# A change to a kernel

A Trainium2 kernel in Tile for eight cores. Each change is traced through the code before it is run; then its result is given, and at the end why.

## The inputs

From the reference program:

~~~python
D_MODEL = 2048
BATCH = 1
SEQ = 256
DEPTH = 2
HEAD_DIM = 64
N_Q_HEADS = 16
N_KV_HEADS = 4
Q_PER_KV = N_Q_HEADS // N_KV_HEADS
ATTN_WIDTH = N_Q_HEADS * HEAD_DIM
KV_WIDTH = N_KV_HEADS * HEAD_DIM
WINDOW = 128
BLOCK = 128
ROPE_THETA = 10000.0
SGU_GROUPS = 8
SGU_GROUP_DIM = 128
SGU_WIDTH = SGU_GROUPS * SGU_GROUP_DIM
CHUNK = 128
N_BRANCHES = 2
D_FF = ((-(-8 * D_MODEL // 3) + 255) // 256) * 256
IN_WIDTH = ATTN_WIDTH + 2 * KV_WIDTH + 2 * SGU_WIDTH + N_BRANCHES * D_MODEL
EPS = 1e-6
kernel_name = "hybrid_gated_swa_sgu_block"
_drawn_inputs = setup_float32
def setup_float32(seed: int = 0) -> dict:
    key = jax.random.key(0)
    ks = jax.random.split(key, 17)
    D = D_MODEL
    def nrm(k, shape, scale):
        return jax.random.normal(k, shape, jnp.float32) * scale
    return {
        "x": nrm(ks[0], (BATCH, SEQ, D), 1.0),
        "mix_norm": 1.0 + nrm(ks[1], (DEPTH, D), 0.02),
        "w_in": nrm(ks[2], (DEPTH, D, IN_WIDTH), D ** -0.5),
        "q_norm": 1.0 + nrm(ks[3], (DEPTH, HEAD_DIM), 0.02),
        "k_norm": 1.0 + nrm(ks[4], (DEPTH, HEAD_DIM), 0.02),
        "sinks": nrm(ks[5], (DEPTH, N_Q_HEADS), 0.5),
        "sgu_ln_g": 1.0 + nrm(ks[6], (DEPTH, SGU_WIDTH), 0.02),
        "sgu_ln_b": nrm(ks[7], (DEPTH, SGU_WIDTH), 0.02),
        "w_spatial": nrm(ks[8], (DEPTH, SGU_GROUPS, CHUNK, CHUNK), 0.5 * CHUNK ** -0.5),
        "b_spatial": 1.0 + nrm(ks[9], (DEPTH, SGU_GROUPS, CHUNK), 0.02),
        "w_attn_branch": nrm(ks[10], (DEPTH, ATTN_WIDTH, D), ATTN_WIDTH ** -0.5),
        "w_sgu_branch": nrm(ks[11], (DEPTH, SGU_WIDTH, D), SGU_WIDTH ** -0.5),
        "w_out": nrm(ks[12], (DEPTH, D, D), D ** -0.5),
        "ffn_norm": 1.0 + nrm(ks[13], (DEPTH, D), 0.02),
        "w_gate": nrm(ks[14], (DEPTH, D, D_FF), D ** -0.5),
        "w_up": nrm(ks[15], (DEPTH, D, D_FF), D ** -0.5),
        "w_down": nrm(ks[16], (DEPTH, D_FF, D), D_FF ** -0.5),
    }
def setup_float32(seed=0):
    import zlib
    import numpy as np
    out = dict(_drawn_inputs(seed))
    spreads = {}
    factors = {'mix_norm': 4.044,
     'q_norm': 8.0,
     'k_norm': 8.0,
     'sinks': 197.044,
     'sgu_ln_g': 24.456,
     'sgu_ln_b': 24.146,
     'b_spatial': 5.525,
     'ffn_norm': 10.292}
    for name, (base, spread) in spreads.items():
        noise = np.random.default_rng([zlib.crc32(name.encode()), seed]).standard_normal(out[name].shape)
        drawn = base * np.exp(spread * noise) if base else spread * noise
        out[name] = __import__('jax').numpy.asarray(drawn.astype(out[name].dtype))
    for name, factor in factors.items():
        out[name] = (out[name] * factor).astype(out[name].dtype)
    return out
def setup_inputs():
    return {k: jnp.asarray(v).astype(jnp.bfloat16) for k, v in setup_float32(0).items()}
~~~

## The kernel

This version passes the check below.

~~~python
import math
import re
import numpy as np
import ml_dtypes
import concourse.bass as bass
from concourse import mybir
A3 = ("core_a", "core_b", "hbm")
BF = mybir.dt.bfloat16
F32 = mybir.dt.float32
I32 = mybir.dt.int32
U16 = mybir.dt.uint16
ALU = mybir.AluOpType
AF = mybir.ActivationFunctionType
AX = mybir.AxisListType
EPS = 1e-6
ALL = [list(range(8))]
GELU_C = math.sqrt(0.044715)
GELU_K = math.sqrt(2.0 / math.pi)
FFCH = ((0, 384), (384, 320))
def input_shard_spec():
    return {
        "sgu_ln_g": (None, A3),
        "sgu_ln_b": (None, A3),
        "w_spatial": (None, A3, None, None),
        "b_spatial": (None, A3, None),
        "sinks": (None, A3),
        "ffn_norm": (None, A3),
        "w_attn_branch": (None, None, A3),
        "w_sgu_branch": (None, None, A3),
        "w_out": (None, None, A3),
        "w_gate": (None, None, A3),
        "w_up": (None, None, A3),
        "w_down": (None, A3, None),
    }
def _tables():
    pos = np.arange(256, dtype=np.float32)
    inv = np.power(np.float32(10000.0), -np.arange(0, 64, 2, dtype=np.float32) / np.float32(64)).astype(np.float32)
    ang = pos[:, None] * inv[None, :]
    c, s = np.cos(ang), np.sin(ang)
    cos = np.concatenate([c, c], axis=1).astype(np.float32)
    sin = np.concatenate([-s, s], axis=1).astype(np.float32)
    q = np.arange(128)[:, None]
    k = np.arange(128)[None, :]
    cur = np.where(k <= q, 0.0, -1e30)
    prev = np.where(k > q, 0.0, -1e30)
    rope = 8.0 * np.concatenate([cos.reshape(2, 128, 64), sin.reshape(2, 128, 64)], axis=2).astype(np.float32)
    rope = np.ascontiguousarray(rope.transpose(1, 0, 2)).reshape(128, 256).view(ml_dtypes.bfloat16)
    bf = ml_dtypes.bfloat16
    return np.concatenate([np.eye(128).astype(bf), rope, prev.astype(bf), cur.astype(bf)], axis=1)
def kernel(tc, ins, outs):
    nc = tc.nc
    out = outs[0]
    consts_d = nc.inline_tensor(_tables().view(np.uint16), name="c_tables")
    V, S, G, T = nc.vector, nc.scalar, nc.gpsimd, nc.tensor
    SYNC = mybir.DependencyInfo(mybir.DependencyClass.Sync, mybir.DependencyReason.DATA)
    with tc.sbuf_pool(name="wp", bufs=1) as wp, tc.sbuf_pool(name="cp", bufs=1) as cp, \
            tc.sbuf_pool(name="xp", bufs=1) as xp, tc.sbuf_pool(name="sp", bufs=1) as sp, \
            tc.sbuf_pool(name="s2", bufs=1) as sq2, \
            tc.psum_pool(name="pb", bufs=4) as pb, tc.psum_pool(name="pt", bufs=4) as pt:
        pid = nc.sync.partition_id()
        pidg = nc.gpsimd.partition_id()
        chain = []
        pace = [3.5]
        def wload(o, i):
            d = nc.sync.dma_start(out=o, in_=i)
            shape = i.shape
            us = 2.0 * float(np.prod(shape)) / 333e3 * (2 if shape[-1] < 256 else 1)
            ahead = 0.0
            for e, t in reversed(chain):
                ahead += t
                if ahead >= pace[0]:
                    tc.add_manual_dep(d.ins, e.ins.name, SYNC, reason="pace")
                    break
            chain.append((d, us))
            return d
        mhalf = cp.tile([128, 3], F32, name="mhalf")
        G.memset(mhalf[:], -0.5)
        consts = cp.tile([128, 896], U16, name="consts")
        S.dma_start(out=consts[:, 0:128], in_=consts_d[:, 0:128])
        g0r = cp.tile([16, 128], BF, name="g0r")
        S.dma_start(out=g0r[:], in_=ins["mix_norm"][0, :].rearrange("(t p) -> t p", p=128))
        gcr = cp.tile([6, 128], BF, name="gcr")
        xt = []
        for h in range(2):
            t = xp.tile([128, 2048], BF, name=f"xt{h}")
            wload(t[:], ins["x"][0, 128 * h:128 * h + 128, :])
            xt.append(t)
        ident = consts[:, 0:128].bitcast(BF)
        rope = consts[:, 128:640].bitcast(F32).rearrange("p (h c) -> p h c", h=2)
        mask_b = consts[:, 640:896].bitcast(BF)
        mask_a = consts[:, 768:896].bitcast(BF)
        def bload(src, shape, name, q=G):
            n = int(np.prod(shape))
            t = cp.tile([128, n], BF, name=name)
            q.dma_start(out=t[:], in_=src.partition_broadcast(128))
            if len(shape) == 1:
                return t
            return [t[:, i * shape[1]:(i + 1) * shape[1]] for i in range(shape[0])]
        qw = bload(ins["q_norm"][:, :].flatten(), (2, 64), "qw")
        kw = bload(ins["k_norm"][:, :].flatten(), (2, 64), "kw")
        lg, lb, snk = [], [], []
        w_sp = cp.tile([128, 2, 128], BF, name="w_sp")
        bs = cp.tile([128, 2], BF, name="bs")
        def load_tables():
            nc.sync.dma_start(out=consts[:, 128:640], in_=consts_d[:, 128:640])
        def load_small():
            snk.extend(bload(ins["sinks"][:, :].flatten(), (2, 2), "snk", nc.sync))
            nc.sync.dma_start(out=w_sp[:], in_=ins["w_spatial"][:, 0].rearrange("l i j -> i l j"))
            lg.extend(bload(ins["sgu_ln_g"][:, :].flatten(), (2, 128), "lg", nc.sync))
            lb.extend(bload(ins["sgu_ln_b"][:, :].flatten(), (2, 128), "lb", nc.sync))
            nc.sync.dma_start(out=gcr[0:4, :], in_=ins["ffn_norm"][:, :].rearrange("l (t p) -> (l t) p", p=128))
            nc.sync.dma_start(out=gcr[4:6, :], in_=ins["mix_norm"][1, bass.ds(pid * 256, 256)].rearrange("(t p) -> t p", p=128))
            nc.sync.dma_start(out=bs[:], in_=ins["b_spatial"][:, 0, :].rearrange("l i -> i l"))
        wd5 = wp.tile([128, 2048], BF, name="wd_5")
        V.memset(wd5[64:128, :], 0.0)
        hTt = [sp.tile([128, 6, 128], BF, name=f"hT{h}") for h in range(2)]
        for h in range(2):
            V.memset(hTt[h][64:128, 5, :], 0.0)
        wsT = []
        W = {}
        def load_mix(l):
            wi = ins["w_in"][l].rearrange("(t p) c -> p t c", p=128)
            w1 = [wp.tile([128, 8, 512], BF, name=f"w1_{kh}") for kh in range(2)]
            qkv = ((0, 128, pid * 128), (128, 64, (pid // 2) * 64 + 1024), (192, 64, (pid // 2) * 64 + 1280))
            uv = ((256, 128, pid * 128 + 1536), (384, 128, pid * 128 + 2560))
            for part in (qkv, uv):
                for q in range(4):
                    for c, n, src in part:
                        wload(w1[q // 2][:, 4 * (q % 2):4 * (q % 2) + 4, c:c + n], wi[:, 4 * q:4 * q + 4, bass.ds(src, n)])
                    if l == 0 and part is qkv and q == 0:
                        load_tables()
                    if l == 0 and part is uv and q == 0:
                        load_small()
                if l == 0 and part is qkv:
                    nc.sync.dma_start(out=consts[:, 640:896], in_=consts_d[:, 640:896])
            wg = []
            for kh in range(2):
                t = wp.tile([128, 8, 512], BF, name=f"wg_{kh}")
                for q in range(4):
                    kq, kd = slice(8 * kh + 2 * q, 8 * kh + 2 * q + 2), slice(2 * q, 2 * q + 2)
                    wload(t[:, kd, 0:256], wi[:, kq, bass.ds(pid * 256 + 3584, 256)])
                    wload(t[:, kd, 256:512], wi[:, kq, bass.ds(pid * 256 + 5632, 256)])
                wg.append(t)
            wa = wp.tile([128, 8, 256], BF, name="wa")
            for q in range(3):
                ks = slice(3 * q, min(3 * q + 3, 8))
                wload(wa[:, ks], ins["w_attn_branch"][l].rearrange("(t p) c -> p t c", p=128)[:, ks])
            ws = wp.tile([128, 8, 256], BF, name="ws")
            for q in range(3):
                ks = slice(3 * q, min(3 * q + 3, 8))
                wload(ws[:, ks], ins["w_sgu_branch"][l].rearrange("(t p) c -> p t c", p=128)[:, ks])
            wo = []
            wov = ins["w_out"][l].rearrange("(t p) c -> p t c", p=128)
            for kh in range(2):
                t = wp.tile([128, 8, 256], BF, name=f"wo_{kh}")
                for q in range(3):
                    k0, k1 = 3 * q, min(3 * q + 3, 8)
                    wload(t[:, k0:k1], wov[:, 8 * kh + k0:8 * kh + k1, :])
                wo.append(t)
            W[l] = dict(w1=w1, wg=wg, wa=wa, ws=ws, wo=wo)
        def load_gu(l):
            wgt, wup = [], []
            gv = ins["w_gate"][l].rearrange("(t p) c -> p t c", p=128)
            uv = ins["w_up"][l].rearrange("(t p) c -> p t c", p=128)
            for q in range(4):
                t = wp.tile([128, 4, 704], BF, name=f"wgt_{q}")
                u = wp.tile([128, 4, 704], BF, name=f"wup_{q}")
                for z in range(4):
                    wload(t[:, z], gv[:, 4 * q + z, :])
                    wload(u[:, z], uv[:, 4 * q + z, :])
                wgt.append(t)
                wup.append(u)
            W[l].update(wgt=wgt, wup=wup)
        def load_down(l):
            wd = [wp.tile([128, 2048], BF, name=f"wd_{q}") for q in range(5)] + [wd5]
            for z in range(2):
                for q in range(6):
                    n = 128 if q < 5 else 64
                    zs = slice(1024 * z, 1024 * z + 1024)
                    wload(wd[q][0:n, zs], ins["w_down"][l, 128 * q:128 * q + n, zs])
            W[l].update(wd=wd)
        def rms(ssq, tag):
            m = sp.tile([128, 1], F32, name="m_" + tag)
            G.tensor_scalar(m[:], ssq, 1.0 / 2048.0, EPS, ALU.mult, ALU.add)
            r = sp.tile([128, 1], F32, name="r_" + tag)
            G.tensor_tensor(r[:], m[:], mhalf[:, 0:1], ALU.pow)
            return m, r
        e1s = [xp.tile([128, 2, 128], BF, name=f"e1s{h}") for h in range(2)]
        e1d = [xp.tile([128, 8, 2, 128], BF, name=f"e1d{h}") for h in range(2)]
        e2s = [xp.tile([128, 2, 128], BF, name=f"e2s{h}") for h in range(2)]
        e2d = [xp.tile([128, 8, 2, 128], BF, name=f"e2d{h}") for h in range(2)]
        e3s = [xp.tile([128, 264], BF, name=f"e3s{h}") for h in range(2)]
        e3d = [xp.tile([128, 8, 264], BF, name=f"e3d{h}") for h in range(2)]
        e4s = xt
        e4d = e1d
        e5s = [xp.tile([128, 264], BF, name=f"e5s{h}") for h in range(2)]
        e5d = [xp.tile([128, 8, 264], BF, name=f"e5d{h}") for h in range(2)]
        shared = [t[:].bitcast(U16) if t.shape[-1] == 264 else t[:] for d in (e1d, e2d, e3d, e5d) for t in d]
        with tc.collective(replica_groups=ALL, shared_outs=shared, sems=28) as cc:
            sems = list(cc.sems)
            for h in range(2):
                G.memset(e3s[h][:], 0.0)
                G.memset(e5s[h][:], 0.0)
            g0p = pt.tile([128, 16], BF, name="ptr")
            T.transpose(g0p[:], g0r[:], ident[0:16, 0:16])
            g0 = cp.tile([128, 16], F32, name="g0")
            V.tensor_copy(g0[:], g0p[:])
            x_own = []
            mr0 = []
            load_mix(0)
            pace[0] = 2.2
            load_gu(0)
            load_down(0)
            ssq0 = []
            for h in range(2):
                sq = e2d[h][:].rearrange("p r a f -> p (r a f)")
                ssq = sp.tile([128, 1], F32, name=f"ssq0{h}")
                S.activation(sq, xt[h][:], AF.Square, accum_out=ssq[:])
                ssq0.append(ssq)
                t = xp.tile([128, 256], F32, name=f"xown{h}")
                G.tensor_copy(t[:], xt[h][:, bass.ds(pidg * 256, 256)])
                x_own.append(t)
            for h in range(2):
                for q in range(4):
                    p = pt.tile([128, 4, 128], BF, name="ptr")
                    for j in range(4):
                        k = 4 * q + j
                        T.transpose(p[:, j, :], xt[h][:, 128 * k:128 * k + 128], ident)
                    if h and q > 1:
                        for j in range(4):
                            S.activation(e5d[h][:, (4 * q + j) // 2, 128 * (j % 2):128 * (j % 2) + 128], p[:, j, :], AF.Copy,
                                         scale=g0[:, 4 * q + j:4 * q + j + 1])
                        continue
                    V.tensor_tensor(e5d[h][:, 2 * q:2 * q + 2, 0:256].rearrange("p a (b c) -> p a b c", b=2), p[:].rearrange("p (a b) c -> p a b c", a=2),
                                    g0[:, 4 * q:4 * q + 4].rearrange("p (a b) -> p a b", a=2).unsqueeze(3).broadcast_to([128, 2, 2, 128]), ALU.mult)
            nsnk, CT, ST, bsf = [], [], [], []
            gcol = cp.tile([128, 6], F32, name="gcol")
            tril = cp.tile([128, 128], BF, name="tril")
            bsft = cp.tile([128, 2], F32, name="bsft")
            def small_consts(l):
                if l == 0:
                    G.tensor_copy(bsft[:], bs[:])
                t = cp.tile([128, 2], F32, name=f"nsnk{l}")
                G.tensor_scalar(t[:], snk[l], -1.0, None, ALU.mult)
                nsnk.append(t)
                bsf.append(bsft[:, l:l + 1])
            def rope_tables(l):
                cl, sl = [], []
                for h in range(2):
                    ct = cp.tile([128, 3, 64], F32, name=f"ct{h}")
                    st = cp.tile([128, 3, 64], F32, name=f"st{h}")
                    for j0, n, w in ((0, 2, qw[l]), (2, 1, kw[l])):
                        bc = lambda a: a.unsqueeze(1).broadcast_to([128, n, a.shape[-1]])
                        G.tensor_tensor(ct[:, j0:j0 + n, :], bc(rope[:, h, 0:64]), bc(w), ALU.mult)
                        G.tensor_tensor(st[:, j0:j0 + n, 0:32], bc(rope[:, h, 64:96]), bc(w[:, 32:64]), ALU.mult)
                        G.tensor_tensor(st[:, j0:j0 + n, 32:64], bc(rope[:, h, 96:128]), bc(w[:, 0:32]), ALU.mult)
                    cl.append(ct)
                    sl.append(st)
                CT.append(cl)
                ST.append(sl)
            def spatial_mask(l):
                wm = sp.tile([128, 128], BF, name="wspm")
                if l == 0:
                    G.tensor_scalar(tril[:], mask_a, -1.0, None, ALU.is_ge)
                G.tensor_tensor(wm[:], w_sp[:, l, :], tril[:], ALU.mult)
                return wm
            def spatial(l, wm):
                p = pt.tile([128, 128], BF, name="ptr")
                T.transpose(p[:], wm[:], ident)
                t = cp.tile([128, 128], BF, name=f"wsT{l}")
                S.activation(t[:], p[:], AF.Copy)
                wsT.append(t)
            def exchange(dst, src, h, **kw):
                recv = sems.pop(0)
                inc = cc.remote_dma_broadcast_einops(dst, src, remote_sem=recv, **kw)
                cc.wait_inc(recv, inc, acquire=[dst])
            def norm_columns():
                p = pt.tile([128, 6], BF, name="ptr")
                T.transpose(p[:], gcr[:], ident[0:6, 0:6])
                V.tensor_copy(gcol[:], p[:])
            def x_ready(h, j0, es, ed, add):
                xg = sp.tile([128, 256], BF, name=f"xgn{h}")
                V.tensor_tensor(xg[:], x_own[h][:], add, ALU.add)
                sq = sp.tile([128, 256], BF, name="sqn")
                S.activation(sq[:], xg[:], AF.Square, accum_out=es[h][:, 256:258].bitcast(F32))
                V.tensor_tensor(x_own[h][:], x_own[h][:], add, ALU.add)
                yield
                p = pt.tile([128, 2, 128], BF, name="ptr")
                for j in range(2):
                    T.transpose(p[:, j, :], xg[:, 128 * j:128 * j + 128], ident)
                V.tensor_tensor(es[h][:, 0:256].rearrange("p (a b) -> p a b", a=2), p[:],
                                gcol[:, j0:j0 + 2].unsqueeze(2).broadcast_to([128, 2, 128]), ALU.mult)
                exchange(ed[h][:].bitcast(U16), es[h][:].bitcast(U16), h, repeat="R p f -> S p R f")
            def norm_stat(ed, h, tag):
                s = sp.tile([128, 1], F32, name="ss_" + tag)
                v = ed[h][:, :, 256:258].bitcast(F32).rearrange("p a b -> p (a b)")
                V.tensor_reduce(s[:], v, AX.X, ALU.add)
                return rms(s[:], tag)
            st = {}
            def xk(h, k):
                return e5d[h][:, k // 2, 128 * (k % 2):128 * (k % 2) + 128]
            def s1(l, h):
                w = W[l]["w1"]
                p = pb.tile([128, 256], F32, name="pbig")
                d = st[l, h] = dict(p=p)
                for k in range(16):
                    T.matmul(p[:], lhsT=xk(h, k), rhs=w[k // 8][:, k % 8, 0:256], start=k == 0, stop=k == 15)
                    if k % 4 == 3:
                        yield
                    if k == 7:
                        m, r = mr0[h] if l == 0 else norm_stat(e5d, h, f"a{h}")
                        d["r"] = r
                        sq = d["sq"] = sp.tile([128, 3, 65], F32, name=f"sqk{h}")
                        G.tensor_scalar(sq[:, :, 64], m[:].broadcast_to([128, 3]), 64.0 * EPS, None, ALU.mult)
                        d["rc"] = sp.tile([128, 1], F32, name=f"rc{h}")
                        G.tensor_scalar(d["rc"][:], r[:], GELU_C, None, ALU.mult)
                        d["hr"] = sp.tile([128, 1], F32, name=f"hr{h}")
                        G.tensor_scalar(d["hr"][:], r[:], 0.5, None, ALU.mult)
            def s1z(l, h):
                w = W[l]["w1"]
                p = pb.tile([128, 256], F32, name="pbig")
                st[l, h]["pz"] = p
                for k in range(16):
                    T.matmul(p[:], lhsT=xk(h, k), rhs=w[k // 8][:, k % 8, 256:512], start=k == 0, stop=k == 15)
                    if k % 4 == 3:
                        yield
            def sgu(l, h):
                d = st[l, h]
                p, r = d["pz"], d["r"]
                c2 = sp.tile([128, 256], F32, name=f"c2{h}")
                S.activation(c2[:], p[:], AF.Square, scale=d["rc"][:])
                z = sp.tile([128, 256], F32, name=f"z{h}")
                S.activation(z[:], p[:], AF.Copy, scale=r[:])
                yield
                V.scalar_tensor_tensor(c2[:], c2[:], 1.0, z[:], ALU.add, ALU.mult)
                S.activation(c2[:], c2[:], AF.Tanh, scale=GELU_K)
                yield
                gl = sp.tile([128, 256], F32, name=f"gl{h}")
                V.scalar_tensor_tensor(gl[:, 128:256], c2[:, 128:256], 1.0, z[:, 128:256], ALU.add, ALU.mult)
                bn = sp.tile([128, 6], F32, name=f"bn{h}")
                V.bn_stats(bn[:], gl[:, 128:256])
                mv = sp.tile([128, 2], F32, name=f"mv{h}")
                V.bn_aggr(mv[:], bn[:])
                lr = sp.tile([128, 1], F32, name=f"lr{h}")
                G.tensor_scalar(lr[:], mv[:, 1:2], 4.0 * EPS, None, ALU.add)
                G.tensor_tensor(lr[:], lr[:], mhalf[:, 0:1], ALU.pow)
                vc = gl[:, 128:256]
                V.scalar_tensor_tensor(vc, gl[:, 128:256], mv[:, 0:1], lg[l], ALU.subtract, ALU.mult)
                V.scalar_tensor_tensor(gl[:, 0:128], c2[:, 0:128], 1.0, z[:, 0:128], ALU.add, ALU.mult)
                yield
                vn = sp.tile([128, 128], BF, name=f"vn{h}")
                V.scalar_tensor_tensor(vn[:], vc, lr[:], lb[l], ALU.mult, ALU.add)
                sps = pt.tile([128, 128], F32, name="ptr")
                T.matmul(sps[:], lhsT=wsT[l][:], rhs=vn[:], start=True, stop=True)
                yield
                so = sp.tile([128, 128], BF, name=f"so{h}")
                V.scalar_tensor_tensor(so[:], sps[:], bsf[l], gl[:, 0:128], ALU.add, ALU.mult)
                tq = pt.tile([128, 128], BF, name="ptr")
                T.transpose(tq[:], so[:], ident)
                S.activation(e1s[h][:, 1, :], tq[:], AF.Copy, scale=0.5)
                exchange(e1d[h][:, :, 1, :], e1s[h][:, 1, :], h, repeat="R p f -> S p R f")
            def attn(l, h):
                d = st[l, h]
                p, r, sq = d["p"], d["r"], d["sq"]
                ct, sn = CT[l][h], ST[l][h]
                nb = 1 + h
                nk = 128 * nb
                S.activation(sq[:, :, 0:64], p[:, 0:192].rearrange("p (a b) -> p a b", a=3), AF.Square)
                ss = sp.tile([128, 3], F32, name=f"ssk{h}")
                V.tensor_reduce(ss[:], sq[:], AX.X, ALU.add)
                rs = sp.tile([128, 3], F32, name=f"rs{h}")
                G.tensor_tensor(rs[:, 2:3], ss[:, 2:3], mhalf[:, 0:1], ALU.pow)
                G.tensor_tensor(rs[:, 0:2], ss[:, 0:2], mhalf[:, 0:2], ALU.pow)
                rp = sp.tile([128, 2], F32, name=f"rp{h}")
                G.tensor_scalar(rp[:], rs[:, 0:2], 0.125, None, ALU.mult)
                rn = sp.tile([128, 2], F32, name=f"rn{h}")
                G.tensor_scalar(rn[:], rs[:, 0:2], -0.125, None, ALU.mult)
                pq = p[:, 0:192].rearrange("p (a b) -> p a b", a=3)
                qa = sp.tile([128, 3, 64], F32, name=f"qa{h}")
                V.tensor_tensor(qa[:], pq, ct[:], ALU.mult)
                qb = sp.tile([128, 3, 64], F32, name=f"qb{h}")
                V.tensor_tensor(qb[:, :, 0:32], pq[:, :, 32:64], sn[:, :, 0:32], ALU.mult)
                V.tensor_tensor(qb[:, :, 32:64], pq[:, :, 0:32], sn[:, :, 32:64], ALU.mult)
                yield
                V.tensor_tensor(qa[:, 2, :], qa[:, 2, :], qb[:, 2, :], ALU.add)
                qr = sp.tile([128, 3, 64], BF, name=f"qr{h}")
                V.tensor_tensor(qr[:, 0:2, :], qa[:, 0:2, :], qb[:, 0:2, :], ALU.add)
                yield
                S.activation(qr[:, 2, :], qa[:, 2, :], AF.Copy, scale=rs[:, 2:3])
                yield
                v = sp.tile([128, 64], BF, name=f"vt{h}")
                S.activation(v[:], p[:, 192:256], AF.Copy, scale=r[:])
                d["v"] = v
                yield
                tp = pt.tile([128, 3, 128], BF, name="ptr")
                for j in range(3):
                    T.transpose(tp[0:64, j, :], qr[:, j, :], ident)
                qk = sp.tile([64, 3, 128], BF, name=f"qkT{h}")
                V.tensor_copy(qk[:], tp[0:64])
                d["qk"] = qk
                sc = pt.tile([128, 2, nk], F32, name="ptr")
                T.matmul(sc[:], lhsT=ident, rhs=(mask_a, mask_b)[h].unsqueeze(1).broadcast_to([128, 2, nk]),
                         start=True, stop=False, skip_group_check=True)
                yield
                for hd in range(2):
                    for b in range(nb):
                        T.matmul(sc[:, hd, 128 * b:128 * b + 128], lhsT=qk[:, hd, :],
                                 rhs=st[l, h - nb + 1 + b]["qk"][:, 2, :],
                                 start=False, stop=True, skip_group_check=True)
                mx = sp.tile([128, 2], F32, name=f"mx{h}")
                V.tensor_reduce(mx[:], sc[:], AX.X, ALU.max)
                nm = sp.tile([128, 2], F32, name=f"nm{h}")
                V.tensor_tensor(nm[:], mx[:], rn[:], ALU.mult)
                yield
                V.tensor_tensor(nm[:], nm[:], nsnk[l][:], ALU.min)
                pr = sp.tile([128, 2, nk], BF, name=f"pr{h}")
                den = sp.tile([128, 2], F32, name=f"den{h}")
                es = sp.tile([128, 2], F32, name=f"es{h}")
                for hd in range(2):
                    S.activation(pr[:, hd, :], sc[:, hd, :], AF.Exp, bias=nm[:, hd:hd + 1], scale=rp[:, hd:hd + 1],
                                 accum_out=den[:, hd:hd + 1])
                V.tensor_tensor(es[:], nm[:], nsnk[l][:], ALU.subtract)
                S.activation(es[:], es[:], AF.Exp)
                yield
                V.tensor_tensor(den[:], den[:], es[:], ALU.add)
                V.reciprocal(den[:], den[:])
                for hd in range(2):
                    V.tensor_scalar(pr[:, hd, :], pr[:, hd, :], den[:, hd:hd + 1], None, ALU.mult)
                yield
                tp = pt.tile([128, 2, nk], BF, name="ptr")
                for hd in range(2):
                    for b in range(nb):
                        T.transpose(tp[:, hd, 128 * b:128 * b + 128], pr[:, hd, 128 * b:128 * b + 128], ident)
                pT = sp.tile([128, 2, nk], BF, name=f"pT{h}")
                V.tensor_copy(pT[:], tp[:])
                yield
                op = pt.tile([128, 128], F32, name="ptr")
                for hd in range(2):
                    for b in range(nb):
                        T.matmul(op[64 * hd:64 * hd + 64, :], lhsT=st[l, h - nb + 1 + b]["v"][:],
                                 rhs=pT[:, hd, 128 * b:128 * b + 128], start=b == 0, stop=b == nb - 1)
                V.tensor_copy(e1s[h][:, 0, :], op[:])
                exchange(e1d[h][:, :, 0, :], e1s[h][:, 0, :], h, repeat="R p f -> S p R f")
            def gates(l, h):
                w = W[l]["wg"]
                p = pb.tile([128, 512], F32, name="pbig")
                for k in range(16):
                    T.matmul(p[:], lhsT=xk(h, k), rhs=w[k // 8][:, k % 8, :], start=k == 0, stop=k == 15)
                    if k % 2 == 1 and k < 15:
                        yield
                t = sp.tile([128, 512], F32, name=f"tg{h}")
                S.activation(t[:], p[:], AF.Tanh, scale=st[l, h]["hr"][:])
                st[l, h]["tg"] = t
            def s2(l, h):
                w, tg = W[l], st[l, h]["tg"]
                mg = sp.tile([128, 2, 256], BF, name=f"mg{h}")
                for j in range(2):
                    p = pt.tile([128, 256], F32, name="ptr")
                    for k in range(8):
                        T.matmul(p[:], lhsT=e1d[h][:, k, j, :],
                                 rhs=w[("wa", "ws")[j]][:, k, :], start=k == 0, stop=k == 7)
                    if j == 0:
                        yield
                    V.scalar_tensor_tensor(mg[:, j, :], tg[:, 256 * j:256 * j + 256], 1.0, p[:], ALU.add, ALU.mult)
                yield
                tp = pt.tile([128, 2, 128], F32, name="ptr")
                for i in range(2):
                    for j in range(2):
                        T.matmul(tp[:, i, :], lhsT=mg[:, j, 128 * i:128 * i + 128], rhs=ident, start=j == 0, stop=j == 1)
                S.activation(e2s[h][:], tp[:], AF.Copy, scale=0.5)
                exchange(e2d[h][:], e2s[h][:], h, repeat="R p a f -> S p R a f")
            def s3(l, h):
                w = W[l]
                p = pt.tile([128, 256], F32, name="ptr")
                for k in range(16):
                    T.matmul(p[:], lhsT=e2d[h][:, k // 2, k % 2, :], rhs=w["wo"][k // 8][:, k % 8, :],
                             start=k == 0, stop=k == 15)
                yield
                yield from x_ready(h, 2 * l, e3s, e3d, p[:])
            def s4(l, h):
                w = W[l]
                t6 = hTt[h]
                hbs = []
                def flip(i):
                    c0, n = FFCH[i]
                    k0, nf = c0 // 128, n // 128
                    hb = hbs[i]
                    tp = pt.tile([128, 3, 128], BF, name="ptr")
                    for j in range(nf):
                        T.transpose(tp[:, j, :], hb[:, 128 * j:128 * j + 128], ident)
                    if n % 128:
                        T.transpose(tp[0:64, nf, :], hb[:, 128 * nf:128 * nf + 64], ident)
                    S.activation(t6[:, k0:k0 + nf, :], tp[:, 0:nf, :], AF.Copy)
                    if n % 128:
                        V.tensor_copy(t6[0:64, k0 + nf, :], tp[0:64, nf, :])
                outer = l == h == 0
                order = [(i, k, k + 2) for k in range(0, 12, 2) for i in range(2)] + [(i, k, k + 2) for i in range(2) for k in (12, 14)] if outer else [(0, 0, 16), (1, 0, 16)]
                ps = {}
                for i, k0, k1 in order:
                    c0, n = FFCH[i]
                    if i not in ps:
                        ps[i] = [pt.tile([128, n], F32, name="ptr") if (l, h, i) == (0, 1, 0) else pb.tile([128, n], F32, name="pbig")
                                 for _ in range(2)]
                    for k in range(k0, k1):
                        for p, nm in zip(ps[i], ("wgt", "wup")):
                            T.matmul(p[:], lhsT=e3d[h][:, k // 2, 128 * (k % 2):128 * (k % 2) + 128],
                                     rhs=w[nm][k // 4][:, k % 4, c0:c0 + n], start=k == 0, stop=k == 15)
                        if i == 0 and k == 7:
                            _, r = norm_stat(e3d, h, f"f{h}")
                            hr = sp.tile([128, 1], F32, name=f"fr{h}")
                            G.tensor_scalar(hr[:], r[:], 0.5, None, ALU.mult)
                            hr2 = sp.tile([128, 1], F32, name=f"fr2{h}")
                            G.tensor_tensor(hr2[:], hr[:], r[:], ALU.mult)
                        if i == 1 and k == (13 if outer else 11):
                            flip(0)
                        if k % 2 == 1 and k < 15:
                            yield
                    if k1 == 16:
                        t = sq2.tile([128, 384], F32, name="fft")[:, 0:n]
                        S.activation(t, ps[i][0][:], AF.Tanh, scale=hr[:])
                        V.scalar_tensor_tensor(t, t, 1.0, ps[i][0][:], ALU.add, ALU.mult)
                        hb = sq2.tile([128, n], BF, name=f"ffh{h}{c0}")
                        V.scalar_tensor_tensor(hb[:], t, hr2[:], ps[i][1][:], ALU.mult, ALU.mult)
                        hbs.append(hb)
                        yield
                flip(1)
            e4f = e4d[1][:].rearrange("p r a f -> p (r a f)")
            piece = {1: (0, 1024), 2: (1024, 1536), 3: (1536, 2048)}
            def slots(flat, c):
                a, b = piece[c]
                return flat[:, a:b].rearrange("p (s f) -> p s f", s=8)
            xres = e5d[1][:].rearrange("p r f -> p (r f)")[:, 0:2048]
            def residual():
                G.memset(xres, 0.0)
                G.tensor_copy(xres[:, bass.ds(pidg * 256, 256)], x_own[1][:])
            def s5(l, h):
                w, hT = W[l], hTt[h]
                last = l == 1 and h == 1
                ps = {}
                order = [(c, z) for c in range(4) for z in range(2)]
                if last or h == 0:
                    order = [(0, 0), (1, 0), (2, 0), (0, 1), (1, 1), (2, 1), (3, 0), (3, 1)]
                for c, half in order:
                    cs = slice(512 * c, 512 * c + 512)
                    if half == 0:
                        ps[c] = pb.tile([128, 512], F32, name="pbig")
                        if last:
                            T.matmul(ps[c][:], lhsT=ident, rhs=xres[:, cs], start=True, stop=False)
                    p = ps[c]
                    for k in range(3 * half, 3 * half + 3):
                        T.matmul(p[:], lhsT=hT[:, k, :], rhs=w["wd"][k][:, cs], start=k == 0 and not last, stop=k == 5)
                    if half:
                        o = e4s[h][:, cs]
                        if c % 2 or (l == 0 and h == 1 and c == 0):
                            S.activation(o, p[:], AF.Copy)
                        else:
                            V.tensor_copy(o, p[:])
                        if last and c:
                            exchange(slots(e4f, c), slots(e4s[h], c), h, rearrange="R p S c -> S p R c")
                    if (c, half) != (3, 1):
                        yield
                if not last:
                    exchange(e4d[h][:].rearrange("p r a f -> p r (a f)"), e4s[h][:].rearrange("p (s c) -> p s c", s=8), h,
                             rearrange="R p S c -> S p R c")
            def s6(l, h):
                o = e2s[h][:].rearrange("p a b -> p (a b)")
                g = e2d[h][:].rearrange("p r a f -> p r (a f)")
                od = out[0, 128 * h:128 * h + 128, :].rearrange("p (r f) -> p r f", r=8)
                def send(a, b):
                    exchange(g[:, :, a:b], o[:, a:b], h, repeat="R p f -> S p R f")
                    nc.sync.dma_start(out=od[:, :, a:b], in_=g[:, :, a:b])
                if l == 1 and h == 0:
                    p = sp.tile([128, 256], F32, name="c20")
                    V.tensor_reduce(p[:], e4d[h][:].rearrange("p r a f -> p (a f) r"), AX.X, ALU.add)
                    V.tensor_tensor(o, x_own[h][:], p[:], ALU.add)
                    send(0, 256)
                elif l == 1:
                    p = pt.tile([128, 256], F32, name="ptr")
                    for c in (1, 2, 3):
                        a, b = 64 * c if c > 1 else 0, 64 * c + 64
                        src = slots(e4f, c)
                        for k in range(8):
                            T.matmul(p[:, a:b], lhsT=ident, rhs=src[:, k], start=k == 0, stop=k == 7)
                        V.tensor_copy(o[:, a:b], p[:, a:b])
                        gf = e2d[h][:].rearrange("p r a f -> p (r a f)")
                        exchange(slots(gf, c), o[:, a:b], h, repeat="R p f -> S p R f")
                        a, b = piece[c]
                        nc.sync.dma_start(out=out[0, 128:256, a:b], in_=gf[:, a:b])
                        if c < 3:
                            yield
                else:
                    p = pt.tile([128, 256], F32, name="ptr")
                    for k in range(8):
                        T.matmul(p[:], lhsT=ident, rhs=e4d[h][:, k].rearrange("p a f -> p (a f)"), start=k == 0, stop=k == 7)
                    yield
                    yield from x_ready(h, 4, e5s, e5d, p[:])
                yield
            rope_tables(0)
            for h in range(2):
                mr0.append(rms(ssq0[h][:], f"x{h}"))
            kinds = dict(S1=s1, SZ=s1z, AT=attn, SG=sgu, G=gates, S2=s2, S3=s3, S4=s4, S5=s5, S6=s6)
            live = {}
            def warm(n):
                p = pt.tile([128, 512], F32, name="ptr")
                for _ in range(n):
                    T.matmul(p[:], lhsT=ident, rhs=xt[0][:, 0:512], start=True, stop=True)
            def go(plan):
                for tok in plan.split():
                    if tok[0] == "D":
                        warm(int(tok[1:]))
                        continue
                    kind, l, h, n = re.fullmatch(r"(S\d|SZ|AT|SG|G)([01])([AB])(\d*)", tok).groups()
                    key = kind, int(l), "AB".index(h)
                    if key not in live:
                        live[key] = kinds[kind](*key[1:])
                    for _ in range(int(n) if n else 99):
                        if next(live[key], "end") == "end":
                            break
            E = mybir.EngineType
            with tc.manual_schedule(engines={E.PE, E.DVE, E.Activation, E.Pool}):
                go("S10A1 S10B1 S10A1 S10B1 S10A1 S10B1 S10A AT0A2 S10B AT0B1 SZ0A1 SZ0B1 AT0A2 AT0B1 AT0A1")
                small_consts(0)
                go("AT0A1 AT0B2 AT0B1 SZ0A1 AT0A1 AT0B1")
                wm = spatial_mask(0)
                go("SZ0B1 AT0A1")
                spatial(0, wm)
                go("AT0B1 SZ0A1 AT0A1 SZ0B1 AT0A AT0B1 SZ0A SG0A1 SZ0B SG0A1 D2 AT0B1 SG0B1 SG0A1 D2 AT0B G0A3 SG0B1 SG0A1 G0A2 SG0A SG0B1 G0A2"
                   " SG0B1 G0A S20A1 SG0B G0B1 S20A1 G0B2 S20A")
                norm_columns()
                go("G0B S20B1 S30A2 S30A S20B1 S20B S40A4 S30B2 S40A2 S30B S40A4")
                rope_tables(1)
                small_consts(1)
                go("S40A2 S40B3 S40A2 S40B3")
                pace[0] = 2.4
                load_mix(1)
                go("S40A2 S50A1 S40B1 S40A S50A S40B5 S60A2 S40B1 S60A")
                wm = spatial_mask(1)
                go("S40B3 S50B1 S11A S40B AT1A2")
                pace[0] = 2.0
                load_gu(1)
                spatial(1, wm)
                go("SZ1A AT1A2 SG1A1 AT1A1 SG1A1 S50B1 AT1A1 G1A2 AT1A1 SG1A1 S50B1 G1A1 AT1A1 S50B1 SG1A1 AT1A1 G1A2 SG1A AT1A S50B2 G1A S21A2 S50B1 S21A S50B")
                pace[0] = 1.9
                load_down(1)
                go("S31A2 S60B1 S31A S60B1 S60B S41A1 S11B2 S41A1 S11B AT1B2 SZ1B AT1B3 S41A1 SG1B1 AT1B1 S41A1 SG1B1 S41A1 AT1B1 SG1B1 S41A1 AT1B1 G1B4 SG1B1 AT1B1 G1B1"
                   " SG1B S41A1 AT1B G1B S41A1 S21B2 S41A1 S21B S41A7 S31B2 S51A2 S31B S41A S51A")
                residual()
                go("S41B10 S61A S41B6 S51B2 S41B S51B S61B2 D3 S61B")
~~~

## The check

Each version is built for the chip and then run in the instruction-level simulator with its race detector on. The run must end, and the outputs must be finite and agree with the reference within bounds. A version can fail by a data race, a semaphore race, a deadlock, NaN or inf, wrong values, a read of memory that it has not written, or a refusal by the build. The simulator fills memory that was never written with NaN and refuses most reads of bytes that still belong to an earlier tile. Tile gives a tile its slot at its first write; tiles of one tag take their slots in the order in which the code first writes them, while other ready work may be reordered; a deadlock over slots is found when the kernel is built.

## Change 1, to the kernel above

~~~diff
--- before.py
+++ after.py
@@ -1,7 +1,6 @@
 import math
 import re
 import numpy as np
-import ml_dtypes
 import concourse.bass as bass
 from concourse import mybir
 A3 = ("core_a", "core_b", "hbm")
@@ -39,18 +38,12 @@
     c, s = np.cos(ang), np.sin(ang)
     cos = np.concatenate([c, c], axis=1).astype(np.float32)
     sin = np.concatenate([-s, s], axis=1).astype(np.float32)
-    q = np.arange(128)[:, None]
-    k = np.arange(128)[None, :]
-    cur = np.where(k <= q, 0.0, -1e30)
-    prev = np.where(k > q, 0.0, -1e30)
     rope = 8.0 * np.concatenate([cos.reshape(2, 128, 64), sin.reshape(2, 128, 64)], axis=2).astype(np.float32)
-    rope = np.ascontiguousarray(rope.transpose(1, 0, 2)).reshape(128, 256).view(ml_dtypes.bfloat16)
-    bf = ml_dtypes.bfloat16
-    return np.concatenate([np.eye(128).astype(bf), rope, prev.astype(bf), cur.astype(bf)], axis=1)
+    return np.ascontiguousarray(rope.transpose(1, 0, 2)).reshape(128, 256)
 def kernel(tc, ins, outs):
     nc = tc.nc
     out = outs[0]
-    consts_d = nc.inline_tensor(_tables().view(np.uint16), name="c_tables")
+    consts_d = nc.inline_tensor(_tables(), name="c_tables")
     V, S, G, T = nc.vector, nc.scalar, nc.gpsimd, nc.tensor
     SYNC = mybir.DependencyInfo(mybir.DependencyClass.Sync, mybir.DependencyReason.DATA)
     with tc.sbuf_pool(name="wp", bufs=1) as wp, tc.sbuf_pool(name="cp", bufs=1) as cp, \
@@ -75,42 +68,38 @@
             return d
         mhalf = cp.tile([128, 3], F32, name="mhalf")
         G.memset(mhalf[:], -0.5)
-        consts = cp.tile([128, 896], U16, name="consts")
-        S.dma_start(out=consts[:, 0:128], in_=consts_d[:, 0:128])
         g0r = cp.tile([16, 128], BF, name="g0r")
         S.dma_start(out=g0r[:], in_=ins["mix_norm"][0, :].rearrange("(t p) -> t p", p=128))
-        gcr = cp.tile([6, 128], BF, name="gcr")
+        row = cp.tile([1, 772], BF, name="row")
+        c0 = 0
+        for nm in ("q_norm", "k_norm", "sgu_ln_g", "sgu_ln_b", "sinks"):
+            n = int(np.prod(ins[nm].shape))
+            S.dma_start(out=row[:, c0:c0 + n], in_=ins[nm][:, :].flatten().unsqueeze(0))
+            c0 += n
+        gcr = cp.tile([8, 128], BF, name="gcr")
+        ropet = cp.tile([128, 256], F32, name="ropet")
+        rope = ropet[:].rearrange("p (h c) -> p h c", h=2)
+        ident_t = cp.tile([128, 128], BF, name="ident")
+        ident = ident_t[:]
+        G.memset(ident, 1.0)
+        G.affine_select(out=ident, in_=ident, pattern=[[-1, 128]], compare_op=ALU.is_equal, fill=0.0, base=0, channel_multiplier=1)
+        ones = cp.tile([1, 128], BF, name="ones")
+        V.memset(ones[:], 1.0)
+        masks = cp.tile([128, 256], BF, name="masks")
+        mask_b = masks[:]
+        mask_a = masks[:, 128:256]
         xt = []
         for h in range(2):
             t = xp.tile([128, 2048], BF, name=f"xt{h}")
             wload(t[:], ins["x"][0, 128 * h:128 * h + 128, :])
             xt.append(t)
-        ident = consts[:, 0:128].bitcast(BF)
-        rope = consts[:, 128:640].bitcast(F32).rearrange("p (h c) -> p h c", h=2)
-        mask_b = consts[:, 640:896].bitcast(BF)
-        mask_a = consts[:, 768:896].bitcast(BF)
-        def bload(src, shape, name, q=G):
-            n = int(np.prod(shape))
-            t = cp.tile([128, n], BF, name=name)
-            q.dma_start(out=t[:], in_=src.partition_broadcast(128))
-            if len(shape) == 1:
-                return t
-            return [t[:, i * shape[1]:(i + 1) * shape[1]] for i in range(shape[0])]
-        qw = bload(ins["q_norm"][:, :].flatten(), (2, 64), "qw")
-        kw = bload(ins["k_norm"][:, :].flatten(), (2, 64), "kw")
-        lg, lb, snk = [], [], []
         w_sp = cp.tile([128, 2, 128], BF, name="w_sp")
-        bs = cp.tile([128, 2], BF, name="bs")
-        def load_tables():
-            nc.sync.dma_start(out=consts[:, 128:640], in_=consts_d[:, 128:640])
+        def load_wsp(l):
+            nc.sync.dma_start(out=w_sp[:, l, :], in_=ins["w_spatial"][l, 0])
         def load_small():
-            snk.extend(bload(ins["sinks"][:, :].flatten(), (2, 2), "snk", nc.sync))
-            nc.sync.dma_start(out=w_sp[:], in_=ins["w_spatial"][:, 0].rearrange("l i j -> i l j"))
-            lg.extend(bload(ins["sgu_ln_g"][:, :].flatten(), (2, 128), "lg", nc.sync))
-            lb.extend(bload(ins["sgu_ln_b"][:, :].flatten(), (2, 128), "lb", nc.sync))
             nc.sync.dma_start(out=gcr[0:4, :], in_=ins["ffn_norm"][:, :].rearrange("l (t p) -> (l t) p", p=128))
             nc.sync.dma_start(out=gcr[4:6, :], in_=ins["mix_norm"][1, bass.ds(pid * 256, 256)].rearrange("(t p) -> t p", p=128))
-            nc.sync.dma_start(out=bs[:], in_=ins["b_spatial"][:, 0, :].rearrange("l i -> i l"))
+            nc.sync.dma_start(out=gcr[6:8, :], in_=ins["b_spatial"][:, 0, :])
         wd5 = wp.tile([128, 2048], BF, name="wd_5")
         V.memset(wd5[64:128, :], 0.0)
         hTt = [sp.tile([128, 6, 128], BF, name=f"hT{h}") for h in range(2)]
@@ -128,11 +117,11 @@
                     for c, n, src in part:
                         wload(w1[q // 2][:, 4 * (q % 2):4 * (q % 2) + 4, c:c + n], wi[:, 4 * q:4 * q + 4, bass.ds(src, n)])
                     if l == 0 and part is qkv and q == 0:
-                        load_tables()
-                    if l == 0 and part is uv and q == 0:
+                        nc.sync.dma_start(out=ropet[:], in_=consts_d[:, :])
+                    if l == 0 and part is qkv and q == 2:
                         load_small()
-                if l == 0 and part is qkv:
-                    nc.sync.dma_start(out=consts[:, 640:896], in_=consts_d[:, 640:896])
+                if part is uv:
+                    load_wsp(l)
             wg = []
             for kh in range(2):
                 t = wp.tile([128, 8, 512], BF, name=f"wg_{kh}")
@@ -205,11 +194,24 @@
             T.transpose(g0p[:], g0r[:], ident[0:16, 0:16])
             g0 = cp.tile([128, 16], F32, name="g0")
             V.tensor_copy(g0[:], g0p[:])
+            rows = cp.tile([128, 772], BF, name="rows")
+            for a, b in ((0, 256), (256, 772)):
+                for c in range(a, b, 512):
+                    e = min(c + 512, b)
+                    p = pt.tile([128, 512], F32, name="ptr")
+                    T.matmul(p[:, 0:e - c], lhsT=ones[:], rhs=row[:, c:e], start=True, stop=True)
+                    if a:
+                        S.activation(rows[:, c:e], p[:, 0:e - c], AF.Copy)
+                    else:
+                        V.tensor_copy(rows[:, c:e], p[:, 0:e - c])
+            qw, kw, lg, lb = ([rows[:, o + i * n:o + i * n + n] for i in range(2)] for o, n in ((0, 64), (128, 64), (256, 128), (512, 128)))
+            snk = [rows[:, 768:770], rows[:, 770:772]]
             x_own = []
             mr0 = []
             load_mix(0)
             pace[0] = 2.2
             load_gu(0)
+            pace[0] = 2.6
             load_down(0)
             ssq0 = []
             for h in range(2):
@@ -234,16 +236,20 @@
                     V.tensor_tensor(e5d[h][:, 2 * q:2 * q + 2, 0:256].rearrange("p a (b c) -> p a b c", b=2), p[:].rearrange("p (a b) c -> p a b c", a=2),
                                     g0[:, 4 * q:4 * q + 4].rearrange("p (a b) -> p a b", a=2).unsqueeze(3).broadcast_to([128, 2, 2, 128]), ALU.mult)
             nsnk, CT, ST, bsf = [], [], [], []
-            gcol = cp.tile([128, 6], F32, name="gcol")
+            gcol = cp.tile([128, 8], F32, name="gcol")
             tril = cp.tile([128, 128], BF, name="tril")
-            bsft = cp.tile([128, 2], F32, name="bsft")
             def small_consts(l):
                 if l == 0:
-                    G.tensor_copy(bsft[:], bs[:])
+                    G.memset(mask_b, 0.0)
+                    G.affine_select(out=masks[:, 0:128], in_=masks[:, 0:128], pattern=[[1, 128]], compare_op=ALU.is_gt, fill=-1e30,
+                                    base=0, channel_multiplier=-1)
+                    G.affine_select(out=mask_a, in_=mask_a, pattern=[[-1, 128]], compare_op=ALU.is_ge, fill=-1e30,
+                                    base=0, channel_multiplier=1)
+                    G.tensor_scalar(tril[:], mask_a, -1.0, None, ALU.is_ge)
                 t = cp.tile([128, 2], F32, name=f"nsnk{l}")
                 G.tensor_scalar(t[:], snk[l], -1.0, None, ALU.mult)
                 nsnk.append(t)
-                bsf.append(bsft[:, l:l + 1])
+                bsf.append(gcol[:, 6 + l:7 + l])
             def rope_tables(l):
                 cl, sl = [], []
                 for h in range(2):
@@ -260,8 +266,6 @@
                 ST.append(sl)
             def spatial_mask(l):
                 wm = sp.tile([128, 128], BF, name="wspm")
-                if l == 0:
-                    G.tensor_scalar(tril[:], mask_a, -1.0, None, ALU.is_ge)
                 G.tensor_tensor(wm[:], w_sp[:, l, :], tril[:], ALU.mult)
                 return wm
             def spatial(l, wm):
@@ -275,8 +279,8 @@
                 inc = cc.remote_dma_broadcast_einops(dst, src, remote_sem=recv, **kw)
                 cc.wait_inc(recv, inc, acquire=[dst])
             def norm_columns():
-                p = pt.tile([128, 6], BF, name="ptr")
-                T.transpose(p[:], gcr[:], ident[0:6, 0:6])
+                p = pt.tile([128, 8], BF, name="ptr")
+                T.transpose(p[:], gcr[:], ident[0:8, 0:8])
                 V.tensor_copy(gcol[:], p[:])
             def x_ready(h, j0, es, ed, add):
                 xg = sp.tile([128, 256], BF, name=f"xgn{h}")
@@ -624,9 +628,9 @@
                 wm = spatial_mask(0)
                 go("SZ0B1 AT0A1")
                 spatial(0, wm)
+                norm_columns()
                 go("AT0B1 SZ0A1 AT0A1 SZ0B1 AT0A AT0B1 SZ0A SG0A1 SZ0B SG0A1 D2 AT0B1 SG0B1 SG0A1 D2 AT0B G0A3 SG0B1 SG0A1 G0A2 SG0A SG0B1 G0A2"
                    " SG0B1 G0A S20A1 SG0B G0B1 S20A1 G0B2 S20A")
-                norm_columns()
                 go("G0B S20B1 S30A2 S30A S20B1 S20B S40A4 S30B2 S40A2 S30B S40A4")
                 rope_tables(1)
                 small_consts(1)
@@ -634,12 +638,14 @@
                 pace[0] = 2.4
                 load_mix(1)
                 go("S40A2 S50A1 S40B1 S40A S50A S40B5 S60A2 S40B1 S60A")
-                wm = spatial_mask(1)
                 go("S40B3 S50B1 S11A S40B AT1A2")
                 pace[0] = 2.0
                 load_gu(1)
+                go("SZ1A AT1A2 SG1A1 AT1A1 SG1A1 S50B1")
+                wm = spatial_mask(1)
+                go("AT1A1")
                 spatial(1, wm)
-                go("SZ1A AT1A2 SG1A1 AT1A1 SG1A1 S50B1 AT1A1 G1A2 AT1A1 SG1A1 S50B1 G1A1 AT1A1 S50B1 SG1A1 AT1A1 G1A2 SG1A AT1A S50B2 G1A S21A2 S50B1 S21A S50B")
+                go("G1A2 AT1A1 SG1A1 S50B1 G1A1 AT1A1 S50B1 SG1A1 AT1A1 G1A2 SG1A AT1A S50B2 G1A S21A2 S50B1 S21A S50B")
                 pace[0] = 1.9
                 load_down(1)
                 go("S31A2 S60B1 S31A S60B1 S60B S41A1 S11B2 S41A1 S11B AT1B2 SZ1B AT1B3 S41A1 SG1B1 AT1B1 S41A1 SG1B1 S41A1 AT1B1 SG1B1 S41A1 AT1B1 G1B4 SG1B1 AT1B1 G1B1"
~~~

### Trace

1. The diff in order:
   - `_tables` returns only the fp32 rope table [128,256]; the identity and both masks leave it.
   - The `consts` tile [128,896] and its three DMAs go. New tiles are `row` [1,772], `gcr` [8,128], `ropet`, `ident_t`, `ones` and `masks` [128,256].
   - `bload` goes, and five DMAs fill `row`.
   - `load_small` keeps the `gcr` loads and adds rows 6:8 from `b_spatial`. `load_wsp(l)` is called once per layer.
   - A broadcast by K=1 matmuls fills `rows` through tag `ptr`.
   - `pace[0] = 2.6` is set before `load_down(0)`.
   - `small_consts(0)` now writes `masks` and `tril`. `bsf` points into `gcol` columns 6 and 7.
   - `norm_columns` moves earlier, as an 8-row transpose.
   - `spatial_mask(1)` and `spatial(1, wm)` move later.

2. Do the widths of `row` add up? `q_norm` gives 2·64 = 128, `k_norm` 128, `sgu_ln_g` on one core 2·128 = 256, `sgu_ln_b` 256 and `sinks` 2·2 = 4, so 772. The slices are qw at 0 and 64, kw at 128 and 192, lg at 256 and 384, lb at 512 and 640, and snk at 768:770 and 770:772. `for o, n in ((0, 64), (128, 64), (256, 128), (512, 128))` agrees with the load order.

3. The broadcast loop, by hand. Pair (0,256): c=0, e=256, copied by `V.tensor_copy`. Pair (256,772): c=256, e=768 fills 512 fp32 = 2 KiB, exactly one bank; then c=768, e=772 fills 4 columns. Each trip has `lhsT=ones[:]` [1,128], `rhs=row[:, c:e]` [1,n] and an output of [128,n], and only the written columns are copied. A product of 1.0 with a bf16 value is exact in fp32 and returns to bf16 unchanged. VectorE and ScalarE may read PSUM. The reads of `rows` in `rope_tables(0)` and `small_consts` come later in the code. `row` and `ones` have writers above the loop. Nothing wrong here.

4. The identity: `G.memset(ident, 1.0)`, then `affine_select` with pattern [[-1,128]], multiplier 1 and `is_equal`. The value is p − j, and the 1.0 is kept where p = j. The target is SBUF, which GpSimd may write. The first reader, `T.transpose(g0p[:], g0r[:], ident[0:16, 0:16])`, follows both writes, and Tile orders the engines.

5. Mask values. `masks[:, 0:128]` keeps 0 where j − p > 0, which is the old `prev` (k > q). `mask_a` keeps 0 where p − j ≥ 0, the old `cur`. The fill is −1e30 as before. `tril` is `mask_a >= -1`, so 1 on kept places. The values match; when they are written is the next question.

6. Who writes `masks` before the first read? The only writers are in `small_consts(l)` under `if l == 0`: `G.memset(mask_b, 0.0)` and two `affine_select`s. Formerly a DMA traced inside `load_mix(0)` wrote these bytes, and that call stands well before any `attn` segment. The removed line is `nc.sync.dma_start(out=consts[:, 640:896], ...)`, and with it goes the wait of the mask matmul on that DMA.

   The reader is in `attn`: `T.matmul(sc[:], lhsT=ident, rhs=(mask_a, mask_b)[h]...`. The segments of the generator are:
   - Segment 1 ends after the two `qb` writes.
   - Segment 2 ends after `qr[:, 0:2, :]`.
   - Segment 3 ends after `qr[:, 2, :]`.
   - Segment 4 ends after `d["v"] = v`.
   - Segment 5 holds the three transposes, `qk`, and the mask matmul, and ends at the yield right after it.

7. How many segments of AT0A run before `small_consts(0)`? The first plan is `"S10A1 S10B1 S10A1 S10B1 S10A1 S10B1 S10A AT0A2 S10B AT0B1 SZ0A1 SZ0B1 AT0A2 AT0B1 AT0A1"`. The token AT0A2 runs segments 1 and 2, the second AT0A2 runs 3 and 4, and the last AT0A1 runs 5. Each `next` in `go` runs to the following yield, so 2 + 2 + 1 = 5 segments, and the mask matmul for h = 0 is traced inside this plan. The line `small_consts(0)` comes after it.

   Could `small_consts(0)` be called earlier elsewhere? The layer-0 call printed is that one, unchanged by the diff; the first altered hunk of the schedule begins further down, at `wm = spatial_mask(0)`. The call sat late because only `nsnk` needed it: segment 7, `V.tensor_tensor(nm[:], nm[:], nsnk[l][:], ALU.min)`, runs in the next plan.

8. Could reordering rescue it? Dependencies follow the order of tracing. The matmul reads `masks` with no earlier writer, so it carries no wait on Pool. The later `G.memset(mask_b, 0.0)` is a write after that read, and so is held behind it. PE and Pool are also both under `manual_schedule`, so each engine's own code order stands. The `masks` pool has `bufs=1` and a slot is given at the first write, which has not been reached. The matmul therefore reads 128 columns never written. The simulator holds NaN there. For h = 1, AT0B has two segments done before `small_consts(0)` and reaches its fifth afterwards, so only h = 0 is struck.

9. The `gcol` bias: `gcr[6:8]` holds `b_spatial` [2,128], and the transpose puts layer l in column 6 + l. `norm_columns()` now runs after `spatial(0, wm)`, while the first read of `bsf[l]` is `sgu` segment 5, in the plan after it. Rows 0:8 are all loaded by `load_small`, called at `qkv`, q == 2. `x_ready` reads columns 0:6 later still. Ordered.

10. `w_sp`: `load_wsp(0)` and `load_wsp(1)` write separate slices, each inside `load_mix(l)`. `spatial_mask(0)` follows the first and `spatial_mask(1)` follows `load_mix(1)`. `wsT[1]` is appended by `spatial(1, wm)` after two segments of SG1A; `sgu` reads `wsT[l]` in segment 4, which falls later in the next plan. The index exists when it is read.

11. The split of the layer-1 plan keeps its tokens: the text before and after `AT1A1` joins to the old string. The new bindings of `c0`, `n`, `e`, `p` in kernel scope do not disturb the nested functions, which bind their own. `pace[0] = 2.6` only changes which earlier load a DMA is tied to.

12. Weighing: one fault was found, and it holds on every schedule. The first layer-0 attention block multiplies the identity by `mask_a` before any instruction has written `masks`. The forecast is failure by a read of unwritten memory. A NaN report downstream is a second name for the same event, and a slot complaint at build a third, less likely, since the tile has no slot when it is read.

Verdict before the run: it reads memory that it has not written, or goes out of bounds (chance of passing: 3 in 100).

### Result

The version read memory that it had not written, or went out of bounds.

~~~text
concourse.bass_interp.WorkerFailure: Worker process crashed during simulation: 1 (exit code 1), 2 (exit code 1), 3 (exit code 1), 4 (exit code 1), 5 (exit code 1), 6 (exit code 1), 7 (exit code 1), 8 (exit code 1)
Worker 1 raised RuntimeError: Attempt to read data for sbuf tensor masks_136 (id: 13) accessed memory that's uninitialized
(The other workers' errors are in this exception's `raised`, and on stderr.)
~~~

## Trying a fix

Steps 6 to 8 found this: `masks_136` in the message is the tile `masks`, read uninitialized by the h = 0 mask matmul before `small_consts(0)` is traced. A repair must build `masks` ahead of the first `go`; building it beside `tril` leaves the plans unchanged.

~~~diff
--- before.py
+++ after.py
@@ -239,12 +239,11 @@
             gcol = cp.tile([128, 8], F32, name="gcol")
             tril = cp.tile([128, 128], BF, name="tril")
+            G.memset(mask_b, 0.0)
+            G.affine_select(out=masks[:, 0:128], in_=masks[:, 0:128], pattern=[[1, 128]], compare_op=ALU.is_gt, fill=-1e30,
+                            base=0, channel_multiplier=-1)
+            G.affine_select(out=mask_a, in_=mask_a, pattern=[[-1, 128]], compare_op=ALU.is_ge, fill=-1e30,
+                            base=0, channel_multiplier=1)
+            G.tensor_scalar(tril[:], mask_a, -1.0, None, ALU.is_ge)
             def small_consts(l):
-                if l == 0:
-                    G.memset(mask_b, 0.0)
-                    G.affine_select(out=masks[:, 0:128], in_=masks[:, 0:128], pattern=[[1, 128]], compare_op=ALU.is_gt, fill=-1e30,
-                                    base=0, channel_multiplier=-1)
-                    G.affine_select(out=mask_a, in_=mask_a, pattern=[[-1, 128]], compare_op=ALU.is_ge, fill=-1e30,
-                                    base=0, channel_multiplier=1)
-                    G.tensor_scalar(tril[:], mask_a, -1.0, None, ALU.is_ge)
                 t = cp.tile([128, 2], F32, name=f"nsnk{l}")
                 G.tensor_scalar(t[:], snk[l], -1.0, None, ALU.mult)
~~~

All 256 mask columns and `tril` are now written in the code before any attention segment, so each mask matmul waits for Pool. No tile, semaphore or PSUM slot is added, and the written values are the same. The remaining risk is a fault that the crash hid, in the broadcast rows, the earlier `norm_columns()` or the later `spatial(1, wm)`. Their writers, slots and readers appear in order, so a pass is likely. Chance of passing: 90 in 100.

The patched version passed the check.

The pass confirms that writing `masks` earlier cures the fault; on a chip the patched version was not run. No order beyond the needed wait is added, and nothing of the change is given up. The cause's "must build `masks` ahead of the first `go`" is too strong: the first plan could be split before its last `AT0A1`, as later plans are split around `spatial_mask`, with the writes placed there.

## Why change 1 failed

The deciding rule is that a version can fail by a read of memory that it has not written; it comes from the check's text. In the earlier kernel the DMA of `consts[:, 640:896]` inside `load_mix(0)` protected the h = 0 mask matmul. On a chip the failing code leaves that matmul adding whatever SBUF held instead of the causal mask, so the output would be harmed (not run).

The trace in hindsight. The forecast was right. Step 7 decided it, and step 8 closed the escape by reordering. Step 7's remark that the call line was unchanged by the diff also holds: within `small_consts`, it was the body that changed. Two side remarks are wrong, and the forecast does not rest on them. Step 7 says that only `nsnk` needed the call, but before the change `small_consts` also made `bsf`, which `sgu` reads. Step 1 lists `gcr` among the new tiles, but it was only widened from [6,128]. The result settles that the simulator refuses the read outright rather than letting NaN reach an output. The row broadcast, the `gcol` bias columns, the earlier `norm_columns` and the later `spatial(1, wm)` stand unchanged in the patched version, which clears steps 2 to 5 and 9 to 11 in the simulator only.

To carry over. When a table that was loaded by DMA is instead built by engine code inside a helper, find where the helper is called and count the generator segments that run before it, to see whether a reader is traced before the first write.
